# A change to a kernel

A Trainium2 kernel in raw Bass. Each change is traced through the code before it is run; then its result is given, and at the end why.

## The inputs

From the reference program:

~~~python
D_MODEL = 1024
BATCH = 1
SEQ = 2048
DEPTH = 1
D_LRU = D_MODEL // 2
D_CM = D_MODEL - D_LRU
D_MIX = D_LRU + D_CM
LRU_HEADS = 8
LRU_HEAD_DIM = D_LRU // LRU_HEADS
CM_GROUPS = 8
CONV_SHORT = 4
CONV_LONG = 31
LRU_C = 8.0
D_FF = ((8 * D_MODEL + 3 * 256 - 1) // (3 * 256)) * 256
D_IN = 2 * D_LRU + 2 * D_CM
EPS = 1e-6
kernel_name = "hymba_style_rglru_conformer_hybrid"
_drawn_inputs = setup_inputs
def setup_inputs(seed: int = 0) -> dict:
    key = jax.random.key(seed)
    ks = jax.random.split(key, 24)
    f32 = jnp.float32
    def nrm(k, shape, fan_in, scale=1.0):
        return jax.random.normal(k, shape, f32) * (scale * fan_in ** -0.5)
    def gain(k, shape):
        return 1.0 + 0.05 * jax.random.normal(k, shape, f32)
    def bias(k, shape):
        return 0.02 * jax.random.normal(k, shape, f32)
    u = jax.random.uniform(ks[9], (DEPTH, D_LRU), f32, 0.9, 0.999)
    a0 = u ** (1.0 / LRU_C)
    lru_lambda = jnp.log(a0) - jnp.log1p(-a0)
    return {
        "x": jax.random.normal(ks[0], (BATCH, SEQ, D_MODEL), f32),
        "norm_mix": gain(ks[1], (DEPTH, D_MODEL)),
        "w_in": nrm(ks[2], (DEPTH, D_MODEL, D_IN), D_MODEL),
        "conv4_w": nrm(ks[3], (DEPTH, CONV_SHORT, D_LRU), CONV_SHORT),
        "conv4_b": bias(ks[4], (DEPTH, D_LRU)),
        "gate_a_w": nrm(ks[5], (DEPTH, LRU_HEADS, LRU_HEAD_DIM, LRU_HEAD_DIM), LRU_HEAD_DIM),
        "gate_a_b": bias(ks[6], (DEPTH, D_LRU)),
        "gate_x_w": nrm(ks[7], (DEPTH, LRU_HEADS, LRU_HEAD_DIM, LRU_HEAD_DIM), LRU_HEAD_DIM),
        "gate_x_b": bias(ks[8], (DEPTH, D_LRU)),
        "lru_lambda": lru_lambda,
        "dw31_w": nrm(ks[10], (DEPTH, CONV_LONG, D_CM), CONV_LONG),
        "dw31_b": bias(ks[11], (DEPTH, D_CM)),
        "cm_ln_g": gain(ks[12], (DEPTH, D_CM)),
        "cm_ln_b": bias(ks[13], (DEPTH, D_CM)),
        "out_norm_lru": gain(ks[14], (DEPTH, D_LRU)),
        "out_norm_cm": gain(ks[15], (DEPTH, D_CM)),
        "w_out": nrm(ks[16], (DEPTH, D_MIX, D_MODEL), D_MIX, 0.5),
        "norm_ffn": gain(ks[17], (DEPTH, D_MODEL)),
        "w_gate": nrm(ks[18], (DEPTH, D_MODEL, D_FF), D_MODEL),
        "w_up": nrm(ks[19], (DEPTH, D_MODEL, D_FF), D_MODEL),
        "w_down": nrm(ks[20], (DEPTH, D_FF, D_MODEL), D_FF, 0.5),
        "norm_final": gain(ks[21], (D_MODEL,)),
    }
def setup_inputs(seed=0):
    import zlib
    import numpy as np
    out = dict(_drawn_inputs(seed))
    spreads = {}
    factors = {'gate_a_b': 8.0,
     'gate_x_b': 8.0,
     'dw31_b': 4.316,
     'cm_ln_g': 2.988,
     'cm_ln_b': 8.0,
     'out_norm_lru': 4.092,
     'out_norm_cm': 3.473,
     'norm_ffn': 3.088}
    for name, (base, spread) in spreads.items():
        noise = np.random.default_rng([zlib.crc32(name.encode()), seed]).standard_normal(out[name].shape)
        drawn = base * np.exp(spread * noise) if base else spread * noise
        out[name] = __import__('jax').numpy.asarray(drawn.astype(out[name].dtype))
    for name, factor in factors.items():
        out[name] = (out[name] * factor).astype(out[name].dtype)
    return out
~~~

## The kernel

This version passes the check below. Parts that the changes do not touch are left out, as marked.

~~~python
from contextlib import ExitStack
import concourse.bass as bass
from concourse import mybir
ALU = mybir.AluOpType
ACT = mybir.ActivationFunctionType
F32 = mybir.dt.float32
F32R = mybir.dt.float32r
BF16 = mybir.dt.bfloat16
P = 128
TILE = 512
KIB = 1024
EPS = 1e-6
LRU_C = 8.0
SCRATCH = 1024
def hybrid_block(nc, x, norm_mix, w_in, conv4_w, conv4_b, gate_a_w, gate_a_b, gate_x_w, gate_x_b,
                 lru_lambda, dw31_w, dw31_b, cm_ln_g, cm_ln_b, out_norm_lru, out_norm_cm,
                 w_out, norm_ffn, w_gate, w_up, w_down, norm_final, out):
    S, D = x.shape[1], x.shape[2]
# ... lines 19 to 24 left out
    HALF = 2 * TILE
    NH = S // HALF
# ... lines 27 to 29 left out
    UNITS = NH * NJ
    PPAIRS = 2 * UNITS
    FI = F // P // 2
# ... lines 33 to 35 left out
    assert D == 2 * CH == 1024 and F % (2 * P) == 0 and S == NH * HALF and NH == 2
# ... lines 37 to 50 left out
    h2_scr = nc.dram_tensor("h2_scr", [NH, P, KD, HALF], F32).ap()
    hs_scr = nc.dram_tensor("hs_scr", [4, P, KD // 2, TILE], F32).ap()
    f_scr = nc.dram_tensor("f_scr", [8, FI, P, NH, TILE], F32).ap()
    x2_scr = nc.dram_tensor("x2_scr", [NT, P, D], F32).ap()
    with ExitStack() as ctx:
# ... lines 56 to 58 left out
        def sem(name):
            return ctx.enter_context(nc.semaphore(name))
# ... lines 61 to 73 left out
        gt = at("gt", [P, 2, HALF], F32, 56 * KIB)
# ... lines 75 to 78 left out
        fs = at("fs", [P, 5, TILE], F32, 204 * KIB)
# ... lines 80 to 143 left out
        WD = {1: ((0, 0), (1, 1), ALU.add), 2: ((0, 0),), 3: ((0, 1), (1, 1), ALU.subtract),
              4: ((1, 0), (0, 0), ALU.subtract), 5: ((1, 1),), 6: ((0, 0), (0, 1), ALU.add), 7: ((1, 0), (1, 1), ALU.add)}
        PLUS, MINUS = ALU.add, ALU.subtract
# ... lines 147 to 170 left out
        acc = ctx.enter_context(nc.psum_tensor("acc", [P, HALF], F32))
# ... lines 172 to 183 left out
        s_act = sem("act_step")
        s_gws = sem("gate_weights_split")
        s_x = [sem(f"x_loaded{s}") for s in range(3)]
        s_std = sem("std_ready")
        s_xn = sem("x_normed")
        s_hhi = sem("h_hi_ready")
        s_hlo = sem("h_lo_ready")
        s_aux_done = [sem(f"aux_done{b}") for b in range(2)]
        s_rr = sem("r_ready")
        s_w = [sem(f"w_loaded{s}") for s in range(2)]
        s_whi = sem("w_hi_ready")
        s_wlo = sem("w_lo_ready")
        s_pair = [sem(f"pair_done{b}") for b in range(4)]
        s_free = [sem(f"pair_free{b}") for b in range(4)]
        s_tap0 = sem("tap0_done")
        s_prod = sem("short_products_ready")
        s_cadd = sem("short_taps_added")
        s_two = sem("two_minus_p_ready")
        s_conv4 = sem("conv4_done")
        s_chi = sem("c_hi_ready")
        s_clo = sem("c_lo_ready")
        s_glu = sem("glu_done")
        s_conv31 = sem("conv31_done")
        s_te = sem("tanh_and_exp_ready")
        s_p = sem("one_minus_a_ready")
        s_q = sem("a2_minus_one_ready")
        s_root = sem("root_ready")
        s_a = sem("a_ready")
        s_ir = sem("i_ready")
        s_ic = sem("ic_done")
        s_sic = sem("sqrt_times_ic")
        s_h = sem("scan_done")
        s_hl = sem("last_state_kept")
        s_fin = sem("unit_final")
        s_dst = [sem(f"d_stored{s}") for s in range(2)]
        s_yst = [sem(f"y_stored{s}") for s in range(2)]
        s_nld = [sem(f"norm_loaded{m}") for m in range(S // TILE)]
        s_fold = sem("chunks_summed")
        s_mean = sem("mean_done")
        s_dc = sem("centred")
        s_sq = sem("squares_ready")
        s_var = sem("var_done")
        s_nstd = sem("ln_std")
        s_dn = sem("ln_scaled")
        s_ysw = sem("swish_done")
        s_sq2 = sem("squares2_ready")
        s_sqy = sem("squares_lru_ready")
        s_rm1 = sem("rms_cm_done")
        s_rm2 = sem("rms_lru_done")
        s_rsty = sem("rms_lru_read")
        s_rsts = sem("rms_cm_read")
        s_rms = sem("rms_ready")
        s_yswst = [sem(f"swish_stored{m}") for m in range(S // TILE)]
        s_yl = [sem(f"y_loaded{s}") for s in range(2)]
        s_yhi = sem("y_hi_ready")
        s_ylo = sem("y_lo_ready")
        s_out = [sem(f"out_bank_done{b}") for b in range(4)]
        s_outf = [sem(f"out_bank_read{b}") for b in range(4)]
        s_xr = [sem(f"residual_loaded{n}") for n in range(4)]
        s_tr = [sem(f"turned{b}") for b in range(2)]
        s_std2 = sem("std2_ready")
        s_hn = sem("hn_ready")
        s_h2c = sem("h2_copied")
        s_h2st = [sem(f"h2_stored{n}") for n in range(2)]
        s_x2st = [sem(f"x2_stored{n}") for n in range(2)]
        s_a0 = sem("first_half_loaded")
        s_sum0 = sem("first_half_sums")
        s_ald = [sem(f"a_loaded{n}") for n in range(7)]
        s_ahi = sem("a_hi_ready")
        s_alo_pool = sem("a_lo_by_pool")
        s_alo_dve = sem("a_lo_by_dve")
        s_mraw = [sem(f"matrix_loaded{b}") for b in range(2)]
        s_t = sem("weight_sums")
        s_mhi = sem("matrix_hi_ready")
        s_mlo = sem("matrix_lo_ready")
        s_pr = [sem(f"product_done{n}") for n in range(7)]
        s_copy = sem("psum_copied")
        s_c = sem("quarter_summed")
        s_silu = sem("silu_done")
# ... lines 263 to 270 stand in the diff
        s_dld = [sem(f"down_operands_loaded{n}") for n in range(2)]
        s_dhi = sem("down_hi_ready")
        s_dlo = sem("down_lo_ready")
        s_down = sem("down_done")
        s_downf = sem("down_read")
        s_x2ld = [sem(f"x2_loaded{r}") for r in range(2)]
        s_fsq = sem("final_row_ready")
        s_ost = sem("out_stored")
        MH = 2 * FI
        MATS = NH * MH
        QUADS = (1, 2, 3, 4)
        N0 = NJ + 1
        SCAN_AT, CENTRE_AT, LATE_AT = 22, 16, 27
        W_OUT_AT = (12, 14, 17, 19)
        CENTRE_AT_LAST, ROW0_AT = 16, 24
        X_NORM_AT = (7, 8, 9, 10, 12, 13, 14, 15)
        X_LO_AT = (9, 10, 11, 12, 14, 15, 16, 17)
        SCAN_AT_LAST = 11
        NORM_STEP = {2: 2, 3: 5}
        TURN_FIRST = {(1, 0, 0): 0, (1, 0, 4): 1, (1, 1, 0): 2, (1, 1, 4): 3}
        TURN_REST = {(0, 0, 1): 4, (0, 0, 5): 5, (0, 1, 1): 6, (0, 1, 5): 7}
        GATES_REST = (0, 0, 5)
        NORM_BETWEEN = (0, 1, 2)
        LOAD_AT, SUM_AT = 10, (12, 13)
        A_LO_POOL = {(0, 0): 1, (0, 1): 2, (0, 6): 3}
        A_LO_DVE = {(0, 2): 1, (0, 3): 2, (0, 4): 3, (0, 5): 4}
        A_LO_DVE.update({(1, n): 5 + n for n in range(7)})
        def copied(m, what):
            return 3 * m + {"y": 1, "p5": 2, "u2": 3}[what]
        def summed_quarter(m, what):
            return 3 * m + {"11": 1, "12": 2, "22": 3}[what]
        def aux_x(g):
            return g if g < TPH else g + NS * (NJ - 1)
        def aux_g(u, st):
            return (TPH if u < NJ - 1 else NT) + NS * u + st
        FOLDS = [(0, "mean"), (0, "lru"), (0, "var"), (1, "var"), (1, "cm")]
        FOLDS += [(2, "mean"), (2, "var"), (2, "lru"), (3, "mean"), (2, "cm"), (3, "var"), (3, "lru"), (3, "cm")]
        def folded(m, what):
            return 2 * (FOLDS.index((m, what)) + 1)
        def yb(w):
            return w % 2 + 2 * (w // TPH)
        AUX_USES = NT + NS * UNITS
        def w_out_gain(k):
            return col(k % NJ, R_ONL if k < NJ else R_ONC)
        block = ctx.enter_context(nc.Block())
        @block.sync
        def _(sp_):
            def load_pair_from(q, a, b):
                sp_.dma_start(w_raw[q % 2][:, 0], a).then_inc(s_w[q % 2], 16)
                sp_.dma_start(w_raw[q % 2][:, 1], b).then_inc(s_w[q % 2], 16)
            def load_pair(q):
                u, which = divmod(q, 2)
                j = u % NJ
                if q >= 2:
                    sp_.wait_ge(s_wlo, q - 1)
                c0 = 2 * CH * (1 - which) + j * P
                load_pair_from(q, w_in_r[:, :, c0:c0 + P], w_in_r[:, :, c0 + CH:c0 + CH + P])
            def load_x(g):
                if g >= 3:
                    sp_.wait_ge(s_aux_done[1], aux_x(g - 3) + 1)
                sp_.dma_start(xt[g % 3][:, :], xr[g]).then_inc(s_x[g % 3], 16)
            def store_d(u):
                h, j = divmod(u, NJ)
                sp_.wait_ge(s_conv31, u + 1)
                sp_.dma_start(d_scr[j, :, h * HALF:(h + 1) * HALF], dst[u % 2][:, :]).then_inc(s_dst[u % 2], 16)
            def store_y(u):
                h, j = divmod(u, NJ)
                sp_.wait_ge(s_fin, u + 1)
                sp_.dma_start(y_scr[j, :, h * HALF:(h + 1) * HALF], gel[u % 2][:, :]).then_inc(s_yst[u % 2], 16)
            load_x(0)
            sp_.dma_start(g_row[:, :], norm_mix.broadcast_to([P, D])).then_inc(s_gmix, 16)
            load_x(1)
            load_x(2)
            load_pair(0)
            rows = [(dw31_w[0], R_DW, TAPS31), (dw31_b, R_DWB, 1), (conv4_w[0], R_C4, TAPS4), (conv4_b, R_C4B, 1),
                    (gate_a_b, R_BA, 1), (gate_x_b, R_BX, 1), (lru_lambda, R_LAM, 1), (cm_ln_g, R_LNG, 1),
                    (cm_ln_b, R_LNB, 1), (out_norm_lru, R_ONL, 1), (out_norm_cm, R_ONC, 1)]
            for src, r, n in rows:
                sp_.dma_start(par_rows[r:r + n, 0:CH], src).then_inc(s_par, 16)
# ... lines 350 to 400 left out
            def load_matrix(m, i=None):
# ... lines 402 to 404 left out
                if i is None:
# ... lines 406 to 491 left out
            def store_operand(m, h, i, at_step):
                step = FI * h + at_step
                source, done = {3: (gt[:, 0, 0:TILE], (s_fm, 3 * step + 1)), 4: (gt[:, 1, TILE:HALF], (s_fm, 3 * step + 3)),
                                1: (fs[:, 0], (s_fsp, 3 * step + 1)), 5: (fs[:, 1], (s_fsp, 3 * step + 2)),
                                7: (fs[:, 2], (s_fsp, 3 * step + 3)), 6: (fs[:, 3], (s_fsd, 2 * step + 1)),
                                2: (fs[:, 4], (s_fsd, 2 * step + 2))}[m]
                sp_.wait_ge(*done)
                sp_.dma_start(f_scr[m, i, :, h].rearrange("a p s -> (a p) s") if not isinstance(i, int)
                              else f_scr[m, i, :, h], source).then_inc(s_fst[m - 1], 16)
# ... lines 501 to 509 left out
            for h in range(NH):
# ... lines 511 to 530 left out
                if h + 1 < NH:
                    next_matrices(h, FI - 1, FI - 1)
                    sp_.wait_ge(s_qst, 64 * len(QUADS))
                    for n in range(7):
                        sp_.wait_ge(s_pr[n], MH)
                        source = {0: quarter(1, "A12"), 1: quarter(1, "A11"), 6: quarter(1, "A22")}.get(n)
                        sp_.dma_start(a_raw[n][:, :, :], hs_scr[n - 2] if source is None else source
# ... lines 538 to 541 left out
            def load_step(j):
                p, k = STEPS[j]
                m, (c0, c1) = DOWN_ORDER[p], CHUNKS[k]
                if p == 0 or k == 0:
                    sp_.wait_ge(s_fst[m - 1], 16 * (NH * FI - (j < 2)))
                if j >= 2:
                    sp_.wait_ge(s_dlo, 2 * (j - 1))
                sp_.dma_start(f_raw[j % 2][:, 0:c1 - c0].rearrange("p c (h s) -> p c h s", h=NH),
# ... lines 550 to 565 left out
            sp_.wait_ge(s_f21, NH * FI)
# ... lines 567 to 580 left out
        def _(pool):
# ... lines 582 to 593 left out
            def split_lo(q):
                pool.wait_ge(s_whi, q + 1)
                g.tensor_tensor(w_lo[q % 2][:, :, :, :], w_raw[q % 2][:, :, :, :], f32(w_hi[q % 2][:, :, :, :]),
                                ALU.subtract).then_inc(s_wlo, 1)
# ... lines 598 to 627 left out
            def short_sums(u):
# ... lines 629 to 631 left out
                g.tensor_tensor(c[:, :], c[:, :], prod[0][:, :], ALU.add).then_inc(s_cadd, 1)
                pool.wait_ge(s_cadd, 2 * u + 1)
                pool.wait_ge(s_prod, 3 * u + 2)
                g.tensor_tensor(c[:, :], c[:, :], prod[1][:, :], ALU.add).then_inc(s_cadd, 1)
                pool.wait_ge(s_cadd, 2 * u + 2)
                pool.wait_ge(s_prod, 3 * u + 3)
                g.tensor_tensor(c[:, :], c[:, :], prod[0][:, :], ALU.add).then_inc(s_conv4, 1)
# ... lines 639 to 642 left out
            def fold(m, what):
                into = ny[m] if what == "lru" else nsq[m]
                source = nd[m] if what == "mean" else into
                pool.wait_ge(*{"mean": (s_nld[m], 32), "lru": (s_sqy, m + 1), "var": (s_sq, m + 1),
                               "cm": (s_sq2, m + 1)}[what])
                g.tensor_tensor(into[:, 0:2], source[:, 0:2], source[:, 2:4], ALU.add).then_inc(s_fold, 1)
                pool.wait_ge(s_fold, folded(m, what) - 1)
                g.tensor_tensor(into[:, 0], into[:, 0], into[:, 1], ALU.add).then_inc(s_fold, 1)
            gated(0)
            for u in range(UNITS):
                if u == N0:
                    fold(0, "mean")
                if u == N0 + 1:
                    fold(0, "lru")
                    fold(0, "var")
                if 2 * u + 2 < PPAIRS:
                    split_lo(2 * u + 2)
                if u >= 1:
                    gated_input(u - 1)
                    decay(u - 1)
                    decay_square(u - 1)
                short_sums(u)
                if u >= 1:
                    scan_input(u - 1)
                pool.wait_ge(s_chi, u + 1)
                g.tensor_tensor(c_lo[:, :], cv[u % 2][:, :], f32(c_hi[:, :]), ALU.subtract).then_inc(s_clo, 1)
                if 2 * u + 3 < PPAIRS:
                    split_lo(2 * u + 3)
                if u + 1 < UNITS:
                    gated(u + 1)
                if u >= 1:
                    output(u - 1)
            def y_lo_part(w):
                pool.wait_ge(s_yhi, w + 1)
                g.tensor_tensor(y_lo[yb(w)][:, :, :], y_raw[yb(w)][:, :, :], f32(y_hi[yb(w)][:, :, :]),
                                ALU.subtract).then_inc(s_ylo, 1)
            def raw_lo(m, b):
                pool.wait_ge(s_mhi, 2 * m + 1)
                g.tensor_tensor(b_lo[b][:, :, :, :], m_raw[b][:, 0:3], f32(b_hi[b][:, :, :, :]), ALU.subtract
                                ).then_inc(s_mlo, 1)
            def sums_lo(m, b):
                pool.wait_ge(s_mhi, 2 * m + 2)
                g.tensor_tensor(t_lo[b][:, :, :, :], t_sum[b][:, :, :, :], f32(t_hi[b][:, :, :, :]), ALU.subtract
                                ).then_inc(s_mlo, 1)
            def a_low(n):
                pool.wait_ge(s_ahi, n + 1)
                g.tensor_tensor(a_lo[n][:, :, :], a_raw[n][:, :, :], f32(a_hi[n][:, :, :]), ALU.subtract
                                ).then_inc(s_alo_pool, 1)
            gated_input(UNITS - 1)
            pool.wait_ge(s_yst[0], 16 * UNITS // 2)
            y_lo_part(0)
            decay(UNITS - 1)
            decay_square(UNITS - 1)
            y_lo_part(1)
            scan_input(UNITS - 1)
            fold(1, "var")
            y_lo_part(2)
            output(UNITS - 1)
            fold(1, "cm")
            for w in range(3, NT):
                if w == NT - 1:
                    raw_lo(0, 0)
                    pool.wait_ge(s_sum0, 4)
                    a_low(0)
                y_lo_part(w)
                for m, first in NORM_STEP.items():
                    if w == {2: 3, 3: 5}[m]:
                        fold(m, "mean")
                    if w - first == 2:
                        fold(m, "var")
                        fold(m, "lru")
                    if w - first == 4:
                        fold(m, "cm")
            def hidden(m, i, n):
                c, st, source, what = ((0, 0, y2s, "11"), (1, 0, u2s, "12"), (1, 1, p5s, "22"))[n]
                tile = gt[:, c, st * TILE:(st + 1) * TILE]
                pool.wait_ge(s_c, summed_quarter(m, what))
                pool.wait_ge(s_silu, 4 * i + n + 1)
                g.tensor_tensor(tile, tile, source[:, :], ALU.mult).then_inc(s_fm, 1)
            def quad_sums(k):
                pool.wait_ge(s_qld, 64 * (k + 1))
                for n, (into, x1, op, x2_, waits) in enumerate(((3, 2, ALU.add, 3, 0), (2, 0, ALU.subtract, 2, 1),
                                                                (0, 3, ALU.subtract, 0, 2), (1, 1, ALU.subtract, 0, 3))):
# ... lines 726 to 742 stand in the diff
                    raw_lo(m + 1, 0)
                else:
                    f_low(0)
                hidden(m, i, 0)
                if not last:
                    sums_lo(m + 1, 0)
                else:
# ... lines 750 to 757 stand in the diff
                pool.wait_ge(s_dhi, 2 * j + 1)
                g.tensor_tensor(f_lo[j % 3][:, 0:n], f_raw[j % 2][:, 0:n], f32(f_hi[j % 3][:, 0:n]), ALU.subtract
                                ).then_inc(s_dlo, 1)
            def wd_low(j):
                c = step_chunks(j)
                n = c[1] - c[0]
                pool.wait_ge(s_dhi, 2 * j + 2)
                g.tensor_tensor(wd_lo[j % 3][:, 0:n], wd_raw[j % 2][:, 0, 0:n], f32(wd_hi[j % 3][:, 0:n]), ALU.subtract
                                ).then_inc(s_dlo, 1)
            a_low(1)
            sums_lo(0, 0)
            for h in range(NH):
                first = MH * h
                for i in range(QUADS[-1] + 1 if h == 0 else 0):
                    gate_block(first + 2 * i, FI * h + i if i else None, i == 1)
                    if h == 0 and i == 0:
                        a_low(6)
                    up_block(first + 2 * i + 1, FI * h + i, first=h == 0 and i == 0)
                    if i in QUADS:
                        quad_sums(QUADS.index(i))
                with pool.Fori(QUADS[-1] + 1 if h == 0 else 0, FI - 1) as i:
                    gate_block(2 * i + first, i + FI * h)
                    up_block(2 * i + first + 1, i + FI * h)
                gate_block(first + MH - 2, FI * (h + 1) - 1)
# ... lines 782 to 788 stand in the diff
        @block.scalar
        def _(act):
            a = nc.scalar
            steps = [0]
            def step(ins):
                steps[0] += 1
                ins.then_inc(s_act, 1)
                act.wait_ge(s_act, steps[0])
            def split_hi(q):
                act.wait_ge(s_w[q % 2], 32 * (q // 2 + 1))
                if q >= 2:
                    act.wait_ge(s_pair[3], q - 1)
                a.copy(w_hi[q % 2][:, :, :, :], w_raw[q % 2][:, :, :, :]).then_inc(s_whi, 1)
            def x_std(g):
                act.wait_ge(s_x[g % 3], 16 * (g // 3 + 1))
                step(a.activation(junk[:, :], xt[g % 3][:, :], ACT.Square, accum_out=ssq[:, g:g + 1]))
                a.activation(rstd[:, g:g + 1], ssq[:, g:g + 1], ACT.Sqrt, bias=eps[:, 0:1], scale=1.0 / D).then_inc(s_std, 1)
            def x_hi(g):
                i = g % TPH
                for b in range(2):
                    act.wait_ge(s_aux_done[b], aux_x(g) + 1)
                    if g == TPH and b == 0:
                        act.wait_ge(s_pair[1], PPAIRS // NH)
                    if g == TPH + TPH // 2 and b == 0:
                        act.wait_ge(s_pair[3], PPAIRS // NH)
                    a.copy(h_hi[:, 4 * b:4 * b + 4, i * P:(i + 1) * P],
                           ps[6 + b].rearrange("p (k s) -> p k s", k=4)).then_inc(s_hhi, 1)
            def squares_lru(m):
                act.wait_ge(s_nld[m], 32)
                a.activation(ny[m][:, :, :], ny[m][:, :, :], ACT.Square).then_inc(s_sqy, 1)
            def squares_cm(m):
                act.wait_ge(s_dc, m + 1)
                a.activation(nsq[m][:, :, :], nd[m][:, :, :], ACT.Square).then_inc(s_sq, 1)
            def norm_std(m, bank):
                act.wait_ge(s_var, m + 1)
                a.activation(nrs[m][:, :], ps[bank], ACT.Sqrt, bias=eps[:, 0:1]).then_inc(s_nstd, 1)
            def norm_rms_lru(m, bank):
                act.wait_ge(s_rm2, m + 1)
                a.activation(rms[:, 8 * m:8 * m + 8:2], ps[bank][:, 0:4], ACT.Sqrt, bias=eps[:, 0:1]).then_inc(s_rsty, 1)
            def norm_rms_cm(m, bank):
                act.wait_ge(s_rm1, m + 1)
                a.activation(rms[:, 8 * m + 1:8 * m + 8:2], ps[bank][:, 0:4], ACT.Sqrt, bias=eps[:, 0:1]).then_inc(s_rsts, 1)
            def norm_swish(m):
                act.wait_ge(s_dn, m + 1)
                for j in range(NJ):
                    a.activation(nd[m][:, j], nd[m][:, j], ACT.Silu, scale=col(j, R_LNG), bias=col(j, R_LNB)
                                 ).then_inc(s_ysw, 1)
                act.wait_ge(s_ysw, NJ * (m + 1))
                a.activation(nsq[m][:, :, :], nd[m][:, :, :], ACT.Square).then_inc(s_sq2, 1)
            def evacuate(u, st, first):
                s = u % 2
                cols = slice(st * TILE, (st + 1) * TILE)
                done = 2 * u + (1 if first else 2)
                act.wait_ge(s_pair[2 * st], done)
                if first:
                    if st == 0 and u >= 2:
                        act.wait_ge(s_conv31, u - 1)
                        act.wait_ge(s_glu, (NS + 1) * (u - 1))
                    a.copy(glu[s][:, PAD31 + st * TILE:PAD31 + (st + 1) * TILE], ps[2 * st]).then_inc(s_free[2 * st], 1)
                else:
                    if st == 0 and u >= 1:
                        act.wait_ge(s_prod, (TAPS4 - 1) * u)
                    a.copy(xl[:, PAD4 + st * TILE:PAD4 + (st + 1) * TILE], ps[2 * st]).then_inc(s_free[2 * st], 1)
                    if st == NS - 1:
                        tap0(u)
                        short_product(u, 1)
                        short_product(u, 2)
                act.wait_ge(s_pair[2 * st + 1], done)
                if first:
                    if u >= 1:
                        act.wait_ge(s_glu, (NS + 1) * (u - 1) + st + 1)
                    a.activation(sg[:, cols], ps[2 * st + 1], ACT.Sigmoid).then_inc(s_free[2 * st + 1], 1)
                else:
                    if st == 0 and u >= 2:
                        act.wait_ge(s_yst[s], 16 * (u // 2))
                    a.activation(gel[s][:, cols], ps[2 * st + 1], ACT.Gelu_apprx_tanh).then_inc(s_free[2 * st + 1], 1)
            def tap0(u):
                h, j = divmod(u, NJ)
                halo = xh[:, j * PAD4:(j + 1) * PAD4]
# ... lines 868 to 1072 left out
            def silu(i, n):
                c, st, what = ((0, 0, "11"), (1, 0, "12"), (1, 1, "22"))[n]
                tile = gt[:, c, st * TILE:(st + 1) * TILE]
                act.wait_ge(s_c, summed_quarter(2 * i, what))
                a.activation(tile, tile, ACT.Silu).then_inc(s_silu, 1)
            def silu21(i, first=False):
                act.wait_ge(s_pr[6], 2 * i + 1)
                if not first:
                    act.wait_ge(s_fsd, 2 * i)
                a.activation(gt[:, 0, TILE:HALF], BANK_X[0], ACT.Silu).then_inc(s_silu, 1)
            def copy_y(m, i, b, first=False):
# ... lines 1084 to 1086 left out
                elif not first:
                    act.wait_ge(s_fm, 3 * i - 2)
                a.copy(y2s[:, :], BANK_Y).then_inc(s_copy, 1)
            def copy_p5(m, i, b, first=False):
# ... lines 1091 to 1093 left out
                elif not first:
                    act.wait_ge(s_fm, 3 * i)
                a.copy(p5s[:, :], BANK_Z).then_inc(s_copy, 1)
            def copy_u2(m, i, b, first=False):
# ... lines 1098 to 1100 left out
                elif not first:
                    act.wait_ge(s_fm, 3 * i - 1)
# ... lines 1103 to 1106 left out
            def gate_block(m, i, first=False, starts=None):
# ... lines 1108 to 1115 left out
                if starts is None:
# ... lines 1117 to 1127 left out
                if starts is not None:
# ... lines 1129 to 1166 left out
            for h in range(NH):
# ... lines 1168 to 1191 left out
        def _(dve):
# ... lines 1193 to 1205 left out
            def x_lo(g):
                i = g % TPH
                for b in range(2):
                    dve.wait_ge(s_hhi, 2 * g + b + 1)
                    cols = slice(i * P, (i + 1) * P)
                    v.tensor_tensor(h_lo[:, 4 * b:4 * b + 4, cols], ps[6 + b].rearrange("p (k s) -> p k s", k=4),
                                    f32(h_hi[:, 4 * b:4 * b + 4, cols]), ALU.subtract).then_inc(s_hlo, 1)
# ... lines 1213 to 1219 left out
            def decay_rate():
# ... lines 1221 to 1223 left out
                step(v.tensor_scalar(z[:, :], e[:, :], 2.0, None, ALU.add))
# ... lines 1225 to 1228 left out
                step(v.tensor_scalar(poly[:, :], z2[:, :], 1.0 / (2 * top + 1), 1.0 / (2 * top - 1), ALU.mult, ALU.add))
                for n in range(top - 2, -1, -1):
                    step(v.tensor_tensor(poly[:, :], poly[:, :], z2[:, :], ALU.mult))
                    step(v.tensor_scalar(poly[:, :], poly[:, :], 1.0 / (2 * n + 1), None, ALU.add))
                step(v.tensor_tensor(poly[:, :], poly[:, :], z[:, :], ALU.mult))
                step(v.tensor_scalar(z2[:, :], lam, -1.0, 0.0, ALU.mult, ALU.max))
                step(v.scalar_tensor_tensor(out=poly[:, :], in0=poly[:, :], scalar=2.0, in1=z2[:, :],
                                            op0=ALU.mult, op1=ALU.add))
                v.tensor_scalar(rate[:, :], poly[:, :], LRU_C / 2, None, ALU.mult).then_inc(s_rate, 1)
                v.tensor_scalar(rate2[:, :], poly[:, :], -LRU_C, None, ALU.mult).then_inc(s_rate, 1)
            def gate_weights_lo():
                dve.wait_ge(s_gws, 1)
                v.tensor_tensor(gw_lo[:, :, :, :], gw_raw[:, :, :, :], f32(gw_hi[:, :, :, :]), ALU.subtract
# ... lines 1242 to 1253 left out
            def norm_centre(m, bank):
                dve.wait_ge(s_mean, m + 1)
                v.tensor_tensor(nd[m][:, :, :], nd[m][:, :, :], ps[bank][:, None, :].broadcast_to([P, NJ, TILE]),
                                ALU.subtract).then_inc(s_dc, 1)
# ... lines 1258 to 1267 left out
            def scan(u):
# ... lines 1269 to 1274 left out
                v.tensor_tensor_scan(cv[s][:, :], uw[:, :], su[:, :], 0.0 if h == 0 else hl[:, j:j + 1],
                                     ALU.mult, ALU.add).then_inc(s_h, 1)
# ... lines 1277 to 1279 left out
            def w_out_lo(n):
                q = PPAIRS + n
                dve.wait_ge(s_whi, q + 1)
                for e in range(2):
                    k = 2 * n + e
                    ins = v.scalar_tensor_tensor(out=wo_lo[:, k], in0=w_raw[q % 2][:, e].rearrange("p k c -> p (k c)"),
                                                 scalar=w_out_gain(k), in1=f32(wo_hi[:, k]),
                                                 op0=ALU.mult, op1=ALU.subtract)
                ins.then_inc(s_wlo, 1)
            def add_row(w, between=None):
# ... lines 1290 to 1295 left out
                for group in range(2):
                    if group and between:
                        between()
                    for dh in range(2):
# ... lines 1300 to 1304 left out
                        v.scalar_tensor_tensor(out=line[:, cols], in0=ps[e],
                                               scalar=rms[:, 2 * w + group:2 * w + group + 1],
                                               in1=line[:, cols], op0=ALU.mult, op1=ALU.add).then_inc(s_outf[e], 1)
            def conv31(u):
# ... lines 1309 to 1311 left out
                for k in range(TAPS31):
# ... lines 1313 to 1333 left out
                    if k == 0:
# ... lines 1335 to 1337 left out
                        ins = v.tensor_scalar(acc[:, :], t[:, 0:HALF], col(j, R_DW), col(j, R_DWB), ALU.mult, ALU.add)
                    else:
# ... lines 1340 to 1342 left out
                        into = dst[u % 2] if k == TAPS31 - 1 else acc
                        ins = v.scalar_tensor_tensor(out=into[:, :], in0=t[:, k:k + HALF], scalar=col(j, R_DW + k),
                                                     in1=acc[:, :], op0=ALU.mult, op1=ALU.add)
# ... lines 1346 to 1354 left out
            def a_low(h, n):
                dve.wait_ge(s_ahi, 7 * h + n + 1)
                v.tensor_tensor(a_lo[n][:, :, :], a_raw[n][:, :, :], f32(a_hi[n][:, :, :]), ALU.subtract
                                ).then_inc(s_alo_dve, 1)
            def first_half_sum(n):
                into, x1, op, x2_ = ((2, 5, ALU.add, 6), (5, 1, ALU.subtract, 5), (3, 2, ALU.subtract, 1),
                                     (4, 0, ALU.subtract, 3))[n]
                if n == 0:
                    dve.wait_ge(s_a0, 64)
                else:
                    dve.wait_ge(s_sum0, n)
                v.tensor_tensor(a_raw[into][:, :, :], a_raw[x1][:, :, :], a_raw[x2_][:, :, :], op
                                ).then_inc(s_sum0, 1)
            def weight_sum(m, b, n, loaded=None):
                t, raw = t_sum[b], m_raw[b]
                into = t[:, (0, 2, 1, 3)[n]]
                if n == 0:
                    dve.wait_ge(s_mraw[b], 64 * loaded)
                if n >= 2:
                    dve.wait_ge(s_t, 4 * m + n)
                in0, in1 = ((raw[:, 3], raw[:, 1]), (raw[:, 2], raw[:, 3]), (raw[:, 2], t[:, 0]),
                            (raw[:, 0], t[:, 1]))[n]
                v.tensor_tensor(into, in0, in1, ALU.subtract).then_inc(s_t, 1)
            def first_weight_sums():
                for n in range(4):
                    weight_sum(0, 0, n, 1)
            for w in range(NT):
                if w:
                    add_row(w, first_weight_sums if w == NT - 1 else None)
                if w == 0:
                    norm_scale(1)
                if w == NT - 1:
                    a_low(0, 2)
                dve.wait_ge(s_std2, w + 1)
                step(v.reciprocal(rstd[:, w:w + 1], rstd[:, w:w + 1]))
                if w == 0:
                    dve.wait_ge(s_gmix, 32)
                    dve.wait_ge(s_rm1, 1)
                if w >= 2:
                    dve.wait_ge(s_tr[1], w - 1)
                v.scalar_tensor_tensor(out=hn[w % 2][:, :], in0=row[w % 4][:, :], scalar=rstd[:, w:w + 1],
                                       in1=g_row[:, :], op0=ALU.mult, op1=ALU.mult).then_inc(s_hn, 1)
                for m, first in NORM_STEP.items():
                    if w - first == 0:
                        norm_centre(m, 4)
                    if w - first == 2:
                        norm_scale(m)
                    if w - first == 4:
                        norm_rms(m)
                if w in SUM_AT:
                    for n in range(2):
                        first_half_sum(2 * SUM_AT.index(w) + n)
            BANK_X = (ps[5], ps[1])
            def sum11(m, i, b, first=False):
                dve.wait_ge(s_pr[1], m + 1)
                dve.wait_ge(s_copy, copied(m, "y"))
                if not b and not first:
                    dve.wait_ge(s_fst[2], 16 * i)
                    dve.wait_ge(s_fsp, 3 * i - 1)
                    dve.wait_ge(s_fsd, 2 * i - 1)
                v.tensor_tensor(y2s[:, :] if b else gt[:, 0, 0:TILE], y2s[:, :], BANK_X[b], ALU.add).then_inc(s_c, 1)
            def sum12(m, i, b, first=False):
                dve.wait_ge(s_pr[4], m + 1)
                dve.wait_ge(s_copy, copied(m, "u2"))
                if not b and not first:
                    dve.wait_ge(s_fsp, 3 * i)
                v.tensor_tensor(u2s[:, :] if b else gt[:, 1, 0:TILE], u2s[:, :], ps[0], ALU.add).then_inc(s_c, 1)
            def sum22(m, i, b, first=False):
                dve.wait_ge(s_pr[5], m + 1)
                dve.wait_ge(s_copy, copied(m, "p5"))
                if not b and not first:
                    dve.wait_ge(s_fst[3], 16 * i)
                    dve.wait_ge(s_fsp, 3 * i)
                    dve.wait_ge(s_fsd, 2 * i)
                v.tensor_tensor(p5s[:, :] if b else gt[:, 1, TILE:HALF], p5s[:, :], BANK_X[b], ALU.add
                                ).then_inc(s_c, 1)
            def hidden21(i):
                tile = gt[:, 0, TILE:HALF]
                dve.wait_ge(s_pr[6], 2 * i + 2)
                dve.wait_ge(s_silu, 4 * i + 4)
                v.tensor_tensor(tile, tile, BANK_X[1], ALU.mult).then_inc(s_f21, 1)
            def f_sum6(i, first=False):
                dve.wait_ge(s_f21, i + 1)
                dve.wait_ge(s_fm, 3 * i + 1)
# ... lines 1439 to 1444 stand in the diff
                    dve.wait_ge(s_fst[1], 16 * i)
                v.tensor_tensor(fs[:, 4], gt[:, 0, TILE:HALF], gt[:, 1, TILE:HALF], ALU.add).then_inc(s_fsd, 1)
            def matrix_block(m, i, b, first=False, count=None, last=False, early=(), late=(), second=False):
                if first and not b:
                    sum11(m, i, b, first)
                    for n in early:
                        a_low(0, n)
                    for n in range(2):
                        dve.wait_ge(s_x2st[n], 16 * NT // 2)
                    for n in range(4):
                        weight_sum(m + 1, 1 - b, n, count)
                else:
                    dve.wait_ge(s_pr[6], m)
                    if not last:
                        weight_sum(m + 1, 1 - b, 0, count)
                    if not b:
                        hidden21(i - 1)
                        f_sum6(i - 1, second)
                    sum11(m, i, b, first)
                    if not last:
                        for n in range(1, 4):
                            weight_sum(m + 1, 1 - b, n)
# ... lines 1467 to 1477 stand in the diff
            matrix_block(0, 0, 0, first=True, count=1, early=(4, 5))
            matrix_block(1, 0, 1, first=True, count=2)
            for h in range(NH):
                if h:
                    matrix_block(MH, FI, 0, count=FI + 1, early=(3, 4, 5), late=(6,))
                    matrix_block(MH + 1, FI, 1, count=FI + 2)
                else:
                    matrix_block(2, 1, 0, count=2, second=True)
                    matrix_block(3, 1, 1, count=3)
                with dve.Fori(1 if h else 2, FI - 1) as i:
                    matrix_block(2 * i + MH * h, i + FI * h, 0, count=i + FI * h + 1)
                    matrix_block(2 * i + MH * h + 1, i + FI * h, 1, count=i + FI * h + 2)
                matrix_block(MH * (h + 1) - 2, FI * (h + 1) - 1, 0, count=FI * (h + 1))
                matrix_block(MH * (h + 1) - 1, FI * (h + 1) - 1, 1, count=FI * (h + 1) + 1, last=h + 1 == NH,
# ... lines 1492 to 1497 stand in the diff
                m, (c0, c1) = DOWN_ORDER[STEPS[j][0]], step_chunks(j)
                if len(WD[m]) > 1:
                    raw = wd_raw[j % 2]
                    dve.wait_ge(s_dld[j % 2], 16 * loads(j))
                    v.tensor_tensor(raw[:, 0, 0:c1 - c0], raw[:, 0, 0:c1 - c0], raw[:, 1, 0:c1 - c0], WD[m][2]
                                    ).then_inc(s_t, 1)
            def down_sums(p, e):
                m = DOWN_ORDER[p]
                dve.wait_ge(s_down, bank_done(p, e))
                if p < 2 and e == 0:
                    dve.wait_ge(s_x2ld[p], 16 * NB)
                for n, (r, dh, op) in enumerate(TO[m]):
                    tile = x2[row_tile(e, r)][:, dh * TILE:(dh + 1) * TILE]
                    ins = v.tensor_tensor(tile, tile, ps[DOWN[e]], op)
                ins.then_inc(s_downf, 1)
            def final_row(e, r):
                n = NB * (1 - r) + e
                tile = x2[row_tile(e, r)]
                if n == 0:
                    dve.wait_ge(s_gmix, 48)
                dve.wait_ge(s_std2, NT + n + 1)
                step(v.reciprocal(rstd[:, n:n + 1], rstd[:, n:n + 1]))
                v.scalar_tensor_tensor(out=tile[:, :], in0=tile[:, :], scalar=rstd[:, n:n + 1], in1=gfin[:, :],
                                       op0=ALU.mult, op1=ALU.mult).then_inc(s_fsq, 1)
            for j, (p, k) in enumerate(STEPS):
                if j + 2 < len(STEPS):
                    wd_sum(j + 2)
                if k == SPP - 1 and p < 6:
                    for e in range(NB):
                        down_sums(p, e)
                if p == 6 and k < 4:
                    for e in range(2):
                        final_row(2 * k + e, 1)
            for e in range(NB):
                down_sums(6, e)
                if e >= 1:
                    final_row(e - 1, 0)
            final_row(NB - 1, 0)
        @block.tensor
        def _(pe):
            def product(bank, lhs, rhs, chunks, start=True, stop=True, before=None, more=False):
                for n, c in enumerate(chunks):
                    if before:
                        before(c)
                    first, last = start and n == 0, stop and n == len(chunks) - 1
                    pe.matmul(bank, lhs[0](c), rhs[0](c), start=first, stop=False, skip_group_check=more)
                    pe.matmul(bank, lhs[0](c), rhs[1](c), start=False, stop=False, skip_group_check=more)
                    mm = pe.matmul(bank, lhs[1](c), rhs[0](c), start=False, stop=last, skip_group_check=more)
                return mm
            def pair(whi, wlo, hhi, hlo, used, tile_ready=None, turn=None):
                for st in range(NS):
                    cols = slice(st * TILE, (st + 1) * TILE)
                    if tile_ready:
                        tile_ready(st)
                    for e in range(2):
                        if used is not None:
                            pe.wait_ge(s_free[2 * st + e], used)
                        product(ps[2 * st + e],
                                (lambda k: whi[:, e, k], lambda k: wlo[:, e, k]),
                                (lambda k: hhi[:, k, cols], lambda k: hlo[:, k, cols]),
                                range(KD), before=turn and (lambda k: turn(st, e, k))).then_inc(s_pair[2 * st + e], 1)
            def turn_x(g):
                pe.wait_ge(s_xn, g + 1)
                for b in range(2):
                    free_aux(b, aux_x(g))
                    for k in range(4):
                        c = (4 * b + k) * P
                        mm = pe.transpose(ps[6 + b][:, k * P:(k + 1) * P], xt[g % 3][:, c:c + P], ident[:, :])
                    mm.then_inc(s_aux_done[b], 1)
            def free_aux(b, use):
                turned = sum(aux_x(g) < use for g in range(NT))
                gates = sum(aux_g(u, st) < use for u in range(UNITS) for st in range(NS))
                if turned:
                    pe.wait_ge(s_hlo, 2 * (turned - 1) + b + 1)
                if gates:
                    pe.wait_ge(s_rr if b == 0 else s_ir, gates)
            def summed(m, what):
                if (m, what) in FOLDS:
                    pe.wait_ge(s_fold, folded(m, what))
# ... lines 1577 to 1609 left out
            def project(q):
# ... lines 1611 to 1616 left out
                def turn(st, e, k):
# ... lines 1618 to 1629 left out
                    if r == 2 * NJ - 1 and h + 1 < NH and (st, e, k) in TURN_FIRST:
# ... lines 1631 to 1719 left out
            def matrix_product(n, m, i, b, new_half=None, first=False):
                if new_half is not None:
# ... lines 1722 to 1766 left out
            for h in range(NH):
# ... lines 1768 to 1771 left out
                two_matrices(MH * (h + 1) - 2, FI * (h + 1) - 1, last=h + 1 == NH, next_half=None if h else 1)
# ... lines 1773 to 1779 left out
            def down_step(j):
                p, k = STEPS[j]
                pe.wait_ge(s_dlo, 2 * j + 2)
                for e in range(NB):
                    if j == 0 and e == 4:
                        pe.wait_ge(s_f21, NH * FI)
# ... lines 1786 to 1820 left out
~~~

## The check

Each version is built for the chip and then run in the instruction-level simulator with its race detector on. The run must end, and the outputs must be finite and agree with the reference within bounds. A version can fail by a data race, a semaphore race, a deadlock, NaN or inf, wrong values, a read of memory that it has not written, or a refusal by the build. The simulator fills memory that was never written with NaN and refuses most reads of bytes that still belong to an earlier tile. The race detector takes semaphore waits and drains, with what follows from them, as order. Queue order serves between TensorE's matmuls and transposes, except in the row-tile case below; on another engine it does not order a compute instruction's write after an earlier compute instruction's read, whatever the distance. It also counts as data races, when nothing orders them, two engines on one PSUM bank and 32-partition quadrant, reads included; two matmuls from different row tiles of one tiling mode into one bank and quadrant; and two Pool instructions in which different Q7 cores both read or both write the same 16 partitions, the cores being counted from each operand's start partition. A wait on an engine's compute instruction covers its earlier compute instructions. Most reads of SBUF or PSUM bytes last written under another tensor's name are refused, padding included.

## Change 1, to the kernel above

~~~diff
--- before.py
+++ after.py
@@ -263,8 +263,8 @@
         s_fm = sem("hidden_done")
         s_f21 = sem("hidden21_done")
         s_fst = [sem(f"f_stored{n}") for n in range(7)]
-        s_fsp = sem("f_sums_by_pool")
-        s_fsd = sem("f_sums_by_dve")
+        s_fsp = sem("f_sums_of_three")
+        s_fsd = sem("f_sums_with_21")
         s_qld = sem("quad_loaded")
         s_qs = sem("quad_summed")
         s_qst = sem("quad_stored")
@@ -726,17 +726,8 @@
                     if waits:
                         pool.wait_ge(s_qs, 4 * k + waits)
                     g.tensor_tensor(quad[:, into], quad[:, x1], quad[:, x2_], op).then_inc(s_qs, 1)
-            def f_sum(n, i, first=False):
-                into, c, st, op = ((0, 1, 1, ALU.add), (1, 1, 0, ALU.add), (2, 1, 1, ALU.subtract))[n]
-                one = gt[:, 1, 0:TILE] if n == 2 else gt[:, 0, 0:TILE]
-                pool.wait_ge(s_fm, 3 * i + 3)
-                if not first:
-                    pool.wait_ge(s_fst[(0, 4, 6)[n]], 16 * i)
-                g.tensor_tensor(fs[:, into], one, gt[:, c, st * TILE:(st + 1) * TILE], op).then_inc(s_fsp, 1)
             def gate_block(m, i=None, first=False):
                 raw_lo(m + 1, 1)
-                if i is not None:
-                    f_sum(2, i - 1, first)
                 sums_lo(m + 1, 1)
             def up_block(m, i, last=False, first=False):
                 if not last:
@@ -750,8 +741,6 @@
                     wd_low(0)
                 hidden(m, i, 1)
                 hidden(m, i, 2)
-                f_sum(0, i, first)
-                f_sum(1, i, first)
             def f_low(j):
                 c = step_chunks(j)
                 n = c[1] - c[0]
@@ -782,7 +771,6 @@
                 up_block(first + MH - 1, FI * (h + 1) - 1, last=h + 1 == NH)
             f_low(1)
             wd_low(1)
-            f_sum(2, NH * FI - 1)
             for j in range(2, len(STEPS)):
                 f_low(j)
                 wd_low(j)
@@ -1439,6 +1427,13 @@
                 if not first:
                     dve.wait_ge(s_fst[5], 16 * i)
                 v.tensor_tensor(fs[:, 3], gt[:, 0, TILE:HALF], gt[:, 0, 0:TILE], ALU.subtract).then_inc(s_fsd, 1)
+            def f_sum(n, i, first=False):
+                into, c, st, op = ((0, 1, 1, ALU.add), (1, 1, 0, ALU.add), (2, 1, 1, ALU.subtract))[n]
+                one = gt[:, 1, 0:TILE] if n == 2 else gt[:, 0, 0:TILE]
+                dve.wait_ge(s_fm, 3 * i + 3)
+                if not first:
+                    dve.wait_ge(s_fst[(0, 4, 6)[n]], 16 * i)
+                v.tensor_tensor(fs[:, into], one, gt[:, c, st * TILE:(st + 1) * TILE], op).then_inc(s_fsp, 1)
             def f_sum2(i, first=False):
                 dve.wait_ge(s_fm, 3 * i + 3)
                 if not first:
@@ -1467,11 +1462,16 @@
                     for n in early:
                         a_low(1, n)
                     if not b and not early:
+                        f_sum(2, i - 1, second)
                         f_sum2(i - 1, second)
                 sum12(m, i, b, first)
                 if not b and early and not first:
+                    f_sum(2, i - 1)
                     f_sum2(i - 1)
                 sum22(m, i, b, first)
+                if b:
+                    f_sum(0, i, first)
+                    f_sum(1, i, first)
                 for n in late:
                     a_low(1, n)
             a_low(0, 3)
@@ -1492,6 +1492,7 @@
                              early=(0, 1) if h + 1 < NH else (), late=(2,) if h + 1 < NH else ())
             hidden21(NH * FI - 1)
             f_sum6(NH * FI - 1)
+            f_sum(2, NH * FI - 1)
             f_sum2(NH * FI - 1)
             DOWN = (2, 3, 6, 7, 4, 5, 0, 1)
             def wd_sum(j):
~~~

### Trace

1. The diff, hunk by hunk.
   - Semaphore labels: `s_fsp` and `s_fsd` get new strings and keep their Python names.
   - Pool: `f_sum` is deleted, with its wait on `s_fm` and its wait on `s_fst[0,4,6]`. It wrote `fs[:, 0..2]` from `gt`.
   - Pool callers: the call in `gate_block`, the two in `up_block`, and the closing `f_sum(2, NH * FI - 1)` are removed.
   - DVE: the same `f_sum` is added, with the same waits, operands and `s_fsp` increment.
   - DVE `matrix_block`: `f_sum(2, i - 1)` is added in two alternative places, before `sum12` or after it. `f_sum(0, i)` and `f_sum(1, i)` are added after `sum22` when `b` is 1.
   - DVE tail: `f_sum(2, NH * FI - 1)` is added before `f_sum2`.

2. Sizes. `D_FF` = (8192 + 767) // 768 * 256 = 11 * 256 = 2816, so `FI` = 11, `MH` = 22 and `MATS` = 44. Half 0 covers i = 0..10 and half 1 covers i = 11..21. No buffer is added. The operands are F32 tiles in SBUF with start partition 0, combined by a two-input `tensor_tensor`, which the Vector engine takes.

3. Does the move keep the increment order of `s_fsp` that the store waits name? `store_operand` waits `3 * step + 1` for `fs[:, 0]`, `+ 2` for `fs[:, 1]` and `+ 3` for `fs[:, 2]`. The DVE order is `f_sum(0, i)`, `f_sum(1, i)` at the end of block 2i+1, then `f_sum(2, i)` in block 2i+2. Step 0 gives counts 1, 2, 3 and step 1 gives 4, 5, 6. The numbering holds, and all increments come from one engine.

4. Who writes what the moved sums read? `hidden` on Pool writes `gt` and increments `s_fm`; `dve.wait_ge(s_fm, 3 * i + 3)` covers all three tiles of step i. Reuse of `fs` slots is covered by `dve.wait_ge(s_fst[(0, 4, 6)[n]], 16 * i)`, for i ≥ 1. For the first trip `first=True` at i = 0 and `second=True` at i - 1 = 0 skip that wait, matching a slot not yet stored. The producer-side order survives.

5. Does DVE stall at the first trip, in block (1, 0, 1)? `f_sum(0, 0, True)` waits `s_fm` ≥ 3. The last `hidden(1, 0, 2)` needs `s_c` ≥ 6, which `sum22` of that same block supplies just before, and `s_silu` ≥ 3. Pool reaches it past `raw_lo(2, 0)` and `sums_lo(2, 0)`, whose weight sums for matrix 2 DVE issues earlier in block 1. The order of ScalarE's split and silu calls is among the left-out lines, so that part of the chain is not settled by printed code.

6. DVE now waits on a semaphore that it alone increments. The readers are `sum11` (`s_fsp` ≥ 3i - 1), `sum12` (`s_fsp` ≥ 3i) and `sum22` (`s_fsp` ≥ 3i), all only for `b` = 0 and not `first`. Is each count reached by instructions that precede the wait on the DVE queue?
   - Block (2, 1, 0), `second=True`, `early` empty: after block 1 the count is 2. `sum11` needs 2. Then `f_sum(2, 0, True)` makes 3, and `sum12` needs 3. It closes.
   - A middle block, i = 5, m = 10: the count on entry is 14. `sum11` needs 14. `f_sum(2, 4)` makes 15, `sum12` needs 15, `sum22` needs 15. It closes.
   - Last of half 0, block (20, 10, 0): it enters with 29, `f_sum(2, 9)` makes 30, `sum12` needs 30. Then block (21, 10, 1) adds `f_sum(0, 10)` and `f_sum(1, 10)`, count 32. Its `early=(0, 1)` does not matter, since both `f_sum(2, ...)` branches require `not b`.

7. The remaining kind of trip is the first block of half 1: `matrix_block(MH, FI, 0, count=FI + 1, early=(3, 4, 5), late=(6,))`, so m = 22, i = 11, b = 0, `first` false, `early` non-empty. It enters with `s_fsp` = 32. `hidden21(10)` and `f_sum6(10)` run; `sum11` needs 3 * 11 - 1 = 32, which is met, and `s_fsd` ≥ 21, which `f_sum6(10)` supplies. Next `a_low(1, 3..5)`. The line `if not b and not early:` is false, so no `f_sum(2, 10)` is issued here.

8. Then comes `sum12(22, 11, 0)`. Its guard `if not b and not first:` is true, and it does `dve.wait_ge(s_fsp, 3 * i)`, that is, `s_fsp` ≥ 33. The count is 32. Could anything else raise it? The only `.then_inc(s_fsp, 1)` in the printed code is now in DVE's `f_sum`; Pool's is deleted, and sync only waits on it. The 33rd increment is `f_sum(2, 10)`, placed under `if not b and early and not first:`, which follows `sum12` in the same block. DVE runs its stream in order (the Trainium skill gives each engine its own program counter and states that VectorE's queue is strict FIFO), so the increment sits behind the wait that needs it.

9. Could the old placement explain the branch? In the kernel above, `f_sum(2, 10)` came from Pool's `gate_block` in the next half, so `sum12` could wait for it from DVE. `f_sum2` on DVE feeds only `s_fsd`, which `sum12` does not wait on; `sum22` does, after `f_sum2` in both branches. Only the moved `f_sum(2, ...)` is late for its reader.

10. Remaining places. At the tail, DVE's `f_sum(2, 21)` brings the total to 66, and `store_operand` for m = 7 at step 21 needs 3 * 21 + 3 = 66, so the final count would fit. WAR on `gt`: `sum11` writes `gt[:, 0, 0:TILE]` after waits covering `f_sum(0)` and `f_sum(1)`, and `sum12` writes `gt[:, 1, 0:TILE]` after 3i. These waits would order the accesses where they can be met.

11. Weighing. The cycle at m = 22 is certain on every schedule: `sum12` needs 33, and the sole source of increment 33 stands behind it on the same engine. No race or value error was found in the printed lines before it; the left-out ScalarE order could only add an earlier stall. The forecast is a hang at the start of the second half.

Verdict before the run: it deadlocks (chance of passing: 3 in 100).

### Result

The version deadlocked.

~~~text
DeadlockException: Deadlock detected!
simulate(): machine quiescent with 10 timeline(s) still parked — deadlock:
  Core 0: DVE waits for an instruction of its own.
  The program has branches, so an instruction said to be still to come may never run.
  Core 0: DVE is stuck at I-4999 (TensorTensor, kernel.py:1409): f_sums_of_three (Sem240) is 32 and must be >= 33. DVE I-5002 (TensorTensor, kernel.py:1436) would add 1, but comes 2 instructions after this wait, on the same engine; 9 more instructions would add to it.
  Core 0: PL is stuck at I-1879 (TensorTensor, kernel.py:681): matrix_hi_ready (Sem219) is 48 and must be >= 49. ACT I-3194 (TensorCopy, kernel.py:1021) would add 1, but comes 7 instructions after I-3182, where ACT is stuck; 7 more instructions would add to it.
  Core 0: SP is stuck at I-900 (DMACopy, kernel.py:499): f_sums_of_three (Sem240) is 32 and must be >= 33. DVE I-5002 (TensorTensor, kernel.py:1436) would add 1, but comes 2 instructions after I-4999, where DVE is stuck; 9 more instructions would add to it.
  Core 0: PE is stuck at I-9356 (EventSemaphore, just before kernel.py:1544): a_lo_by_dve (Sem215) is 10
~~~

## Trying a fix

Steps 7 and 8 found it: DVE's own stuck line, `f_sums_of_three` at 32 needing 33, is `sum12(22, 11, 0)`, and I-5002 is `f_sum(2, 10)` behind it. SP needs the same count. `f_sum(2, i - 1)` must precede `sum12` in the `early` block too; `f_sum2` may stay.

~~~diff
--- before.py
+++ after.py
@@ -1462,10 +1462,10 @@
                     for n in early:
                         a_low(1, n)
+                    if not b:
+                        f_sum(2, i - 1, second)
                     if not b and not early:
-                        f_sum(2, i - 1, second)
                         f_sum2(i - 1, second)
                 sum12(m, i, b, first)
                 if not b and early and not first:
-                    f_sum(2, i - 1)
                     f_sum2(i - 1)
                 sum22(m, i, b, first)
~~~

Increment 33 now precedes both waits for it. `f_sum(2, 10)` needs `s_fm` of 33, which Pool had passed: it was stuck on count 49, in `raw_lo(24, 0)`, beyond `hidden(21, 10, 2)`. Its store wait of 160 lies behind SP's stuck wait for 33. Counts still end at 66. The risk is the second half and the down phase, never reached: left-out lines there may have relied on Pool performing these sums. Chance of passing: 83 in 100.

The patched version passed the check.

The run confirms that all counts on `s_fsp` are met through the tail; the patched version was not run on a chip. The patch cures the fault and gives up nothing: `sum12` needed increment 33 already, and with it that sum's waits. No other printed place shows the slip. The forecast's "Its store wait of 160 lies behind SP's stuck wait for 33" is wrong if "behind" is read, as in step 8, as later in the stream: the patched version passed, so the store that brings the count to 160 stands ahead of SP's wait for 33. The forecast's "the second half and the down phase, never reached" is too wide: the failed run had entered the second half, where DVE stood in block 22, and had not gone beyond its start.

## Why change 1 failed

The deciding rule is from the Trainium skill: VectorE's queue is strict FIFO, so an increment placed behind a wait in that stream can never release it. Before the change the same wait in `sum12` was safe because Pool made the increment from `gate_block`, in an independent stream. A chip would therefore hang too (not run).

The trace in hindsight. The forecast was right. Step 8 decided it, resting on the count from step 7. Step 5 left ScalarE's order open in the left-out lines; the run passed that block and stopped in the second half, so no stall occurred there. Step 7's `a_low(1, 3..5)` before `sum12` fits `a_lo_by_dve` at 10: four calls for the first half and six for the second. Step 10 found no second fault, and the patched version met the tail count of 66.

To carry over. When work moves onto an engine that already waits on its semaphore, recount increments against waits in that engine's program order for every branch, including the boundary trip whose branch orders the calls differently.
